# A change to a kernel

A Trainium2 kernel in Tile. Each change is traced through the code before it is run; then its result is given, and at the end why.

## The inputs

From the reference program:

~~~python
D_MODEL = 1024
BATCH = 1
SEQ = 256
DEPTH = 4
N_MIXERS = 3
D_FF = 2816
EPS = 1e-6
GDN_HEADS = 8
GDN_DK = 128
GDN_DV = 128
GDN_CONV = 4
GDN_CHUNK = 64
SC_WIDTH = 3
NSA_HEADS = 16
NSA_KV_HEADS = 4
NSA_GROUP = NSA_HEADS // NSA_KV_HEADS
NSA_DH = 64
CMP_BLOCK = 32
CMP_STRIDE = 16
CMP_HIDDEN = 256
SLC_BLOCK = 64
SLC_TOPK = 16
N_LOCAL = 2
WINDOW = 512
NSA_Q_BLOCK = 32
ROPE_THETA = 10000.0
NEG = -1e30
FORCE = 1e9
N_GDN = (DEPTH + 2) // 3
N_SC = (DEPTH + 1) // 3
N_NSA = DEPTH // 3
kernel_name = "hybrid_gdn_shortconv_nsa_macaron"
~~~

The reference program's inputs, by name, type and shape:

~~~text
x: float32 [1, 256, 1024]
positions: int32 [1, 256]
ffn_norm: float32 [4, 2, 1024]
ffn_w_gate_up: float32 [4, 2, 1024, 5632]
ffn_w_down: float32 [4, 2, 2816, 1024]
mixer_norm: float32 [4, 1024]
gdn_w_in: float32 [2, 1024, 4112]
gdn_conv_w: float32 [2, 4, 3072]
gdn_A_log: float32 [2, 8]
gdn_dt_bias: float32 [2, 8]
gdn_out_norm: float32 [2, 128]
gdn_w_out: float32 [2, 1024, 1024]
sc_w_in: float32 [1, 1024, 3072]
sc_conv_w: float32 [1, 3, 1024]
sc_w_out: float32 [1, 1024, 1024]
nsa_w_in: float32 [1, 1024, 2608]
nsa_q_norm: float32 [1, 64]
nsa_k_norm: float32 [1, 3, 64]
nsa_cmp_pe: float32 [1, 2, 32, 64]
nsa_cmp_w1: float32 [1, 2, 2048, 256]
nsa_cmp_b1: float32 [1, 2, 256]
nsa_cmp_w2: float32 [1, 2, 256, 64]
nsa_cmp_b2: float32 [1, 2, 64]
nsa_w_out: float32 [1, 1024, 1024]
~~~

## The kernel

This version passes the check below. Parts that the changes do not touch are left out, as marked.

~~~python
from contextlib import ExitStack
import concourse.bass as bass
import concourse.tile as tile
from concourse import mybir
from concourse._compat import with_exitstack
F32 = mybir.dt.float32
F32R = mybir.dt.float32r
BF16 = mybir.dt.bfloat16
I32 = mybir.dt.int32
AF = mybir.ActivationFunctionType
OP = mybir.AluOpType
AX = mybir.AxisListType
D = 1024
S = 256
DFF = 2816
KT = D // 128
FT = DFF // 128
EPS = 1e-6
ROPE_THETA = 10000.0
PI, TWO_PI = 3.1415925, 6.283185307179586
TWO_PI_PARTS = (6.28125, 0.0019350051879882812, 3.0199159819e-07)
ROUND = 12582912.0
GELU = 0.7978845608028654
class Weights:
    ROOM, LOADS = 6, 4
    def __init__(self, tc, ctx):
        self.nc = tc.nc
        self.raw_pool = ctx.enter_context(tc.tile_pool(name="raw", bufs=self.LOADS))
        self.part_pool = ctx.enter_context(tc.tile_pool(name="parts", bufs=self.ROOM))
        self.srcs, self.halves, self.last, self.kept = [], [], {}, set()
        self.raw, self.parts = {}, {}
        self.loaded = self.high = self.low = self.retired = self.freed = 0
    def add(self, srcs, halves):
        first, piece = len(self.srcs), len(self.halves) // 2
        self.srcs += srcs
        for n, view in halves:
            self.last[first + n] = len(self.halves)
            self.halves.append((first + n, view))
        return list(range(piece, len(self.halves) // 2))
    def keep(self, srcs):
        first = len(self.srcs)
        self.srcs += srcs
        self.kept.update(range(first, len(self.srcs)))
        return list(range(first, len(self.srcs)))
    def plain(self, c):
        return self.raw[c]
    def release(self, c):
        self.kept.remove(c)
        self.last[c] = -1
        self.free()
    def free(self):
        while self.freed < self.loaded and self.freed not in self.kept and self.last[self.freed] < self.low:
            self.freed += 1
        self.load()
    @staticmethod
    def view(t, dims):
        n = 1
        for d in dims:
            n *= d
        names = "abc"[:len(dims)]
        return t[:, :n].rearrange(f"p ({' '.join(names)}) -> p {' '.join(names)}", **dict(zip(names, dims)))
    def load(self):
        while self.loaded < min(self.freed + self.LOADS, len(self.srcs)):
            src = self.srcs[self.loaded]
            raw = self.view(self.raw_pool.tile([128, 2048], F32, name="raw"), src.shape[1:])
            if len(src.shape) == 4:
                for b in range(src.shape[2]):
                    self.nc.sync.dma_start(raw[:, :, b], src[:, :, b])
            else:
                self.nc.sync.dma_start(raw, src)
            self.raw[self.loaded] = raw
            self.loaded += 1
    def half(self, g):
        c, view = self.halves[g]
        return view(self.raw[c])
    def hi(self):
        g = self.high
        if g >= len(self.halves) or g >= self.retired + self.ROOM or self.halves[g][0] >= self.loaded:
            return
        raw = self.half(g)
        self.parts[g] = [self.view(self.part_pool.tile([128, 1024], F32R, name=x), raw.shape[1:])
                         for x in ("whi", "wlo")]
        self.nc.scalar.activation(self.parts[g][0], raw, AF.Copy)
        self.high += 1
    def lo(self, engine=None):
        g = self.low
        if g >= self.high:
            return
        (engine or self.nc.vector).tensor_sub(self.parts[g][1], self.half(g), self.parts[g][0])
        self.low += 1
        self.free()
    def ahead(self, i):
        while self.high < min(2 * i + 2, len(self.halves), self.retired + self.ROOM):
            before = self.high
            self.hi()
            self.lo()
            if self.high == before:
                break
        while self.low < self.high:
            self.lo()
    def use(self, i):
        assert 2 * i + 2 <= min(len(self.halves), self.retired + self.ROOM)
        self.ahead(i)
        assert self.low >= 2 * i + 2
    def retire(self, i):
        self.retired = 2 * i + 2
    def part(self, i, k):
        n = self.parts[2 * i][0].shape[1]
        return [x[:, k % n] for x in self.parts[2 * i + k // n]]
@with_exitstack
def kernel_body(ctx, tc, plan, a, out):
    nc = tc.nc
    ctx.enter_context(tc.manual_schedule())
    const = ctx.enter_context(tc.tile_pool(name="const", bufs=1))
    big = ctx.enter_context(tc.tile_pool(name="big", bufs=1))
    work = ctx.enter_context(tc.tile_pool(name="work", bufs=2))
    psum = ctx.enter_context(tc.tile_pool(name="psum", bufs=1, space=bass.MemoryType.PSUM))
    W = Weights(tc, ctx)
    def bank(tag="acc"):
        return psum.tile([128, 512], F32, name=tag, tag=tag, bufs=4)
    def mid():
        return bank("mid")
    def b8(dt, name, shape=(KT, S)):
        return big.tile([128, *shape], dt, name=name, tag="b8", bufs=10)
    def t2(name, shape=(2, S), dt=F32):
        return work.tile([128, *shape], dt, name=name, tag="t2", bufs=8)
    def add_pairs(w):
        w = w.rearrange("(k p) (t n) -> p k t n", p=128, t=2)
        ids = []
        for c in range(0, w.shape[3], 256):
            ids += W.add([w[:, h:h + 4, :, c:c + 256] for h in (0, 4)],
                         [(h, lambda r, s=s: r[:, :, :, s * 128:(s + 1) * 128]) for s in range(2) for h in range(2)])
        return ids
    def add_rows(w, rows):
        w = w.rearrange("(k p) n -> p k n", p=128)
        ids = []
        for c in range(0, rows // 128, 2):
            ids += W.add([w[:, c:c + 2]], [(0, lambda r, s=s: r[:, s:s + 1]) for s in range(2)])
        return ids
    def add_cols(w, c0, n):
        w = w.rearrange("(k p) n -> p k n", p=128)
        ids = []
        for c in range(c0, c0 + n, 512):
            ids += W.add([w[:, h:h + 4, c:c + 512] for h in (0, 4)],
                         [(h, lambda r, s=s: r[:, :, s * 256:(s + 1) * 256]) for s in range(2) for h in range(2)])
        return ids
    def add_wide(w, c):
        w = w.rearrange("(k p) n -> p k n", p=128)
        return W.add([w[:, h:h + 4, c:c + 512] for h in (0, 4)],
                     [(h, lambda r, s=s: r[:, 2 * s:2 * s + 2]) for h in range(2) for s in range(2)])
    steps = []
    for kind, layer, i in plan:
        if kind == "ffn":
            steps.append((add_pairs(a["ffn_w_gate_up"][layer, i]), add_rows(a["ffn_w_down"][layer, i], DFF)))
        if kind == "gdn":
            w = a["gdn_w_in"][i]
            steps.append((add_pairs(w[:, :2 * D]), add_pairs(w[:, 2 * D:4 * D]), add_rows(a["gdn_w_out"][i], D)))
        if kind == "nsa":
            w = a["nsa_w_in"][i]
            w1 = a["nsa_cmp_w1"][i].rearrange("s (h m p) n -> s h p m n", h=2, p=128)
            steps.append((add_wide(w, 1536), add_cols(w, 1024, 512), add_wide(w, 2048), W.keep([w1[0, 0], w1[0, 1]]),
                          add_wide(w, 0), W.keep([w1[1, 0], w1[1, 1]]), add_wide(w, 512),
                          add_rows(a["nsa_w_out"][i], D)))
        if kind == "sc":
            w = a["sc_w_in"][i]
            steps.append((add_pairs(w[:, D:]), add_cols(w, 0, D), add_rows(a["sc_w_out"][i], D)))
    W.load()
    ij = const.tile([128, 128], I32, name="ij")
    nc.gpsimd.iota(ij, pattern=[[1, 128]], base=0, channel_multiplier=-1)
    ident = const.tile([128, 128], F32, name="ident")
    nc.vector.tensor_scalar(ident, ij, 0.0, None, op0=OP.is_equal)
    ones = const.tile([128, 128], F32, name="ones")
    nc.vector.memset(ones, 1.0)
    neghalf = const.tile([128, 16], F32, name="neghalf")
    nc.vector.memset(neghalf, -0.5)
    x = const.tile([128, KT, S], F32, name="x")
    xin = b8(F32, "xin", (2, D))
# ... lines 178 to 181 left out
    p = bank()
    nc.tensor.transpose(p[:, :96], norm_rows, ident[:96, :96])
    norms = const.tile([128, 96], F32, name="norms")
    nc.vector.tensor_copy(norms, p[:, :96])
    for k in range(0, KT, 2):
        p = bank().rearrange("p (k t) -> p k t", k=2)
        for kk in range(2):
            for t in range(2):
                nc.tensor.transpose(p[:, kk, t * 128:(t + 1) * 128],
                                    xin[:, t, (k + kk) * 128:(k + kk + 1) * 128], ident)
        nc.vector.tensor_copy(x[:, k:k + 2], p)
    class Normed:
        pass
    def norm_start():
        n = Normed()
        n.hi, n.lo = b8(F32R, "xhi"), b8(F32R, "xlo")
        n.sq = b8(F32, "sq")
        return n
    def norm_hi(n, k, col):
        for kk in (k, k + 1):
            nc.scalar.activation(n.hi[:, kk], x[:, kk], AF.Copy, scale=norms[:, col + kk:col + kk + 1])
        nc.scalar.activation(n.sq[:, k:k + 2], x[:, k:k + 2], AF.Square)
    def norm_lo(n, k, col):
        for kk in (k, k + 1):
            nc.vector.scalar_tensor_tensor(n.lo[:, kk], x[:, kk], norms[:, col + kk:col + kk + 1], n.hi[:, kk],
                                           op0=OP.mult, op1=OP.subtract)
    def norm_squares(n):
        for m in (4, 2, 1):
            nc.vector.tensor_add(n.sq[:, :m], n.sq[:, :m], n.sq[:, m:2 * m])
    def norm_sums(n):
        p = bank()
        for t in range(2):
            nc.tensor.matmul(p[:, t:t + 1], n.sq[:, 0, t * 128:(t + 1) * 128], ones[:, :1], start=True, stop=True)
        n.r = work.tile([128, 2], F32, name="rcol")
        nc.vector.tensor_scalar(n.r, p[:, :2], 1.0 / D, EPS, op0=OP.mult, op1=OP.add)
        nc.gpsimd.tensor_tensor(n.r, n.r, neghalf[:, :2], op=OP.pow)
    def norm_rows(n):
        dg = t2("dg", (2, 128))
        for t in range(2):
            nc.vector.tensor_scalar(dg[:, t], ident, n.r[:, t:t + 1], None, op0=OP.mult)
        p = bank()[:, :S]
        nc.tensor.matmul(p, ones, dg, start=True, stop=True)
        W.lo()
        n.rb = work.tile([128, S], F32, name="rb")
        nc.vector.tensor_copy(n.rb, p)
    def mm3(o, w, x, first, last):
        nc.tensor.matmul(o, w[0], x[0], start=first, stop=False, skip_group_check=True)
        nc.tensor.matmul(o, w[0], x[1], start=False, stop=False, skip_group_check=True)
        nc.tensor.matmul(o, w[1], x[0], start=False, stop=last, skip_group_check=True)
    def pair(tag="acc"):
        return bank(tag).rearrange("p (s t) -> p s t", s=2)
    def rest(steps):
        while True:
            try:
                next(steps)
            except StopIteration as end:
                return end.value
    def add_rows_steps(pieces, inputs, ktiles, scale, next_col):
        outs = [pair("mid") for _ in range(4)]
        nn = None
# ... lines 242 to 268 left out
    def add_rows_out(*args):
        return rest(add_rows_steps(*args))
    def two_cols(j, acc, ks, n):
        for k in ks:
            hi, lo = W.part(j, k)
            if len(hi.shape) == 2:
                hi, lo = (v.rearrange("p (s c) -> p s c", s=2) for v in (hi, lo))
            for s in range(2):
                mm3(acc[:, s], (hi[:, s], lo[:, s]), (n.hi[:, k], n.lo[:, k]), k == 0 and s == 0, k == KT - 1)
    def dense(j, n, between=None):
        acc = pair()
        W.use(j)
        two_cols(j, acc, range(4), n)
        if between:
            between()
        two_cols(j, acc, range(4, KT), n)
        W.retire(j)
        return acc
    def two_first(pieces, n):
        accs = [dense(pieces[0], n), pair()]
        W.use(pieces[1])
# ... lines 290 to 300 left out
        return accs
    def ffn(pieces, n, next_col, loads):
        gu, dn = pieces
        hh, hl = [], []
# ... lines 305 to 323 left out
        accs = two_first(gu, n)
# ... lines 325 to 332 left out
    sc_taps = const.tile([128, 24], F32, name="sc_taps")
    def sc_consts():
        sc_rows = t2("sc_rows", (128,))[:24]
        nc.gpsimd.dma_start(sc_rows, a["sc_conv_w"].rearrange("l w (k p) -> (l w k) p", p=128))
        p = bank()
        nc.tensor.transpose(p[:, :24], sc_rows, ident[:24, :24])
        nc.vector.tensor_copy(sc_taps, p[:, :24])
    def sc(pieces, n, next_col):
        cx, bs, outs = pieces
# ... lines 342 to 359 left out
        accs = two_first(cx, n)
        rb2 = work.tile([128, S], F32, name="rb2", bufs=1)
# ... lines 362 to 379 left out
    G = Gdn()
    dram = ctx.enter_context(tc.tile_pool(name="dram", bufs=1, space=bass.MemoryType.DRAM))
    def small(name, shape, dt=F32):
        return work.tile([128, *shape], dt, name=name, bufs=1)
    def gdn_masks():
# ... lines 385 to 389 left out
        def shifted(src, n, f):
            nc.vector.tensor_scalar(i, src, n, None, op0=OP.logical_shift_right)
            nc.vector.tensor_copy(f, i)
            nc.vector.tensor_scalar(o, i, 1, None, op0=OP.bitwise_and)
        def before(n, name):
            p, c, d = (ff[:, q] for q in range(3))
            m = const.tile([128, 128], F32, name=name)
            shifted(ic, n, c)
            shifted(ip, n, p)
            nc.vector.tensor_copy(m, o)
            nc.vector.tensor_sub(d, p, c)
            nc.vector.scalar_tensor_tensor(m, d, 1.0, m, op0=OP.is_equal, op1=OP.mult)
            return m, p
        G.half = const.tile([128, 8], F32, name="half")
        nc.vector.memset(G.half, 0.5)
        G.m1, p = before(5, "gm1")
        i32 = t2("i32", (8, 32), I32)
        nc.gpsimd.iota(i32, pattern=[[-4, 8], [1, 32]], base=0, channel_multiplier=0)
        G.eye32 = const.tile([128, 8, 32], F32, name="eye32")
        nc.vector.tensor_copy(G.eye32, i32)
        nc.vector.tensor_scalar(G.eye32, G.eye32, p[:, :1], None, op0=OP.is_equal)
        G.m2, _ = before(6, "gm2")
        G.tri = const.tile([128, 128], F32, name="tri")
        nc.vector.tensor_scalar(G.tri, ij, 0.0, None, op0=OP.is_ge)
        if not hasattr(G, "identb"):
            G.identb = const.tile([128, 128], BF16, name="identb")
            nc.vector.tensor_copy(G.identb, ident)
        G.neg = const.tile([128, 2, 128], BF16, name="trineg")
# ... lines 418 to 428 left out
        on = small("onorm", (1,))
# ... lines 430 to 441 left out
        g.on = small("onhalf", (1,))
        nc.vector.tensor_scalar(g.on, on, 0.5, None, op0=OP.mult)
# ... lines 444 to 493 left out
    def converted(k, engine=None):
        if k in (1, 3):
            W.hi()
        if k == 4:
            W.lo(engine)
        if k == 6:
            W.lo()
    def tiles(j, n, engine=None):
        acc = pair()
        W.use(j)
        for k in range(KT):
            if k:
                yield
            two_cols(j, acc, [k], n)
            converted(k, engine)
        W.retire(j)
        return [acc]
    class Dense:
        def __init__(self, work):
            self.tails, self.done = [], 0
            self.steps, self.finished = self.run(work), False
        def run(self, work):
            for products, tail in work:
                acc = yield from products
                self.tails.append(tail(acc))
                yield
            self.finished = True
        def pump(self):
            self.tails = [t for t in self.tails if next(t, self) is not self]
        def fill(self, steps):
            for _ in range(steps):
                next(self.steps, None)
                self.done += 1
                self.pump()
        def until(self, step):
            self.fill(max(0, step - self.done))
        def meet(self, condition):
            while not condition():
                self.fill(1)
            print("met", self.done)
        def products(self):
            for _ in self.steps:
                self.done += 1
                self.pump()
    def l2(name, shape=(2, S), dt=F32):
        return work.tile([128, *shape], dt, name=name, tag="l2", bufs=5)
    def wait(steps):
        for _ in range(steps):
            yield
    def conv_silu(t, taps, tiles, o):
        for s, m in enumerate(tiles):
            nc.scalar.activation(o[:, s], t[:, s], AF.Copy, scale=taps[:, 72 + m:73 + m])
        yield from wait(2)
        for s, m in enumerate(tiles):
            for j in (1, 2, 3):
                c = (3 - j) * 24 + m
                nc.vector.scalar_tensor_tensor(o[:, s, j:], t[:, s, :S - j], taps[:, c:c + 1], o[:, s, j:],
                                               op0=OP.mult, op1=OP.add)
        yield from wait(4)
        nc.scalar.activation(t, o, AF.Tanh, scale=0.5)
        yield from wait(2)
        nc.vector.scalar_tensor_tensor(o, t, 1.0, o, op0=OP.add, op1=OP.mult)
    def four(tag="mid"):
        return bank(tag).rearrange("p (x c) -> p x c", x=4)
    def gdn(pieces, n, next_col, g):
        qk, vg, outs = pieces
        ss = small("ss", (2, 4, 2, 2))
        cq = small("gcq", (2, 4, 2))
        QK, H = {}, []
# ... lines 563 to 569 left out
        def scaled(acc):
            while not hasattr(n, "rb"):
                yield
            t = t2("g_t")
            nc.vector.tensor_mul(t, acc, n.rb[:, None, :].to_broadcast([128, 2, S]))
            yield
            return t
        def head_in(h, acc):
            t = yield from scaled(acc)
            o = l2("g_qk")
            yield from conv_silu(t, g.taps, (h, 8 + h), o)
            yield from wait(3)
            QK[h] = o
        def head_mid(h):
# ... lines 584 to 613 left out
        def vg_in(m, acc):
# ... lines 615 to 619 left out
            yield from conv_silu(t[:, :1], g.taps, (16 + m,), o)
            yield from wait(3)
            p = bank()[:, :256].rearrange("p (t c) -> p t c", t=2)
            for t in range(2):
# ... lines 624 to 628 left out
        def lanes(q):
# ... lines 630 to 646 left out
            db = dram.tile([4, 8, 32, 32], F32, name="db", bufs=2)
            di = dram.tile([4, 8, 32, 32], F32, name="di", bufs=2)
# ... lines 649 to 656 left out
            X = t2("g_inv", (2, 8, 32))
            V, T = X[:, 0], X[:, 1].rearrange("p e c -> p (e c)")
            nc.gpsimd.tensor_copy(V, G.eye32)
            yield from wait(3)
            M = h.ivt
            flat = db.rearrange("b h e c -> (b h) (e c)")
            nc.sync.dma_start(M.rearrange("p x c -> p (x c)"),
                              bass.AP(tensor=flat.tensor, offset=flat.offset, ap=[[0, 4], [1024, 32], [1, 1024]]))
            yield from wait(6)
            M = M.rearrange("p x (y c) -> p (x y) c", c=32)
            for k in range(31):
# ... lines 668 to 674 left out
            for r in range(4):
                nc.sync.dma_start(di.rearrange("b h (i r) c -> (b h) r i c", r=4)[:, r], V[32 * r:32 * r + 32])
            yield from wait(4)
            for b in range(4):
                r = slice(32 * b, 32 * b + 32)
                nc.sync.dma_start(h.iv[r, :, r], di[b].rearrange("h e c -> e h c"))
            yield from wait(16 if q == 0 else 10)
            h.ready = True
        def merges(q, tag):
            h = H[q]
            iv, ivt = ([v[:, 4 * x:4 * x + 4] for x in range(2)] for v in (h.iv, h.ivt))
            B = [h.B[:, 4 * x:4 * x + 4] for x in range(2)]
# ... lines 687 to 712 left out
        def scan(q, tag):
            h = H[q]
            D = h.D.rearrange("p (e t) -> p e t", t=2)
            v = h.v.rearrange("p (e t) c -> p e t c", t=2)
            iv, wT = h.iv, h.ivt[:, :4]
            def every(f):
                p = four(tag)
                for e in range(4):
                    f(e, p[:, e])
                return p
# ... lines 723 to 731 left out
            def new(e, o):
                nc.tensor.matmul(o, iv[:, 2 * e + 1], v[:, e, 1], start=True, stop=False)
                nc.tensor.matmul(o, wT[:, e], h.S[:, e], start=False, stop=True)
# ... lines 735 to 737 left out
            def out(e, o):
                nc.tensor.matmul(o, h.qd[:, e], h.S[:, e], start=True, stop=False)
                nc.tensor.matmul(o, h.ga[:, e, 1, 0], v[:, e, 1], start=False, stop=True)
# ... lines 741 to 770 left out
        dense = Dense([(tiles(qk[h], n, nc.gpsimd if h > 1 else None), lambda acc, h=h: head_in(h, acc[0])) for h in range(8)]
                      + [(tiles(vg[m], n), lambda acc, m=m: vg_in(m, acc[0])) for m in range(8)])
# ... lines 773 to 779 left out
        for _, steps in zip(decays, (2, 11, 2)):
            dense.fill(steps)
        for h in range(8):
# ... lines 783 to 785 left out
            if h % 4 == 3:
                dense.tails.append(lanes(h // 4))
                dense.pump()
        def during(chain, steps):
            for _ in chain:
                dense.fill(steps)
# ... lines 792 to 794 left out
        def outputs(q, tag):
            s, f = scan(q, tag), [finish(q, t, tag) for t in range(2)]
            for stage in ((s,), (s,), (s, f[0]), (s, f[0]), (f[1], f[0]), (f[1],), (f[1],)):
                for x in stage:
                    next(x)
                yield
# ... lines 801 to 803 left out
        early = iter(range(15))
        def filled(steps):
            for _ in range(steps):
                if next(early, None) is not None:
                    next(rows)
# ... lines 809 to 811 left out
        for chain, steps in ((merges(1, "acc"), 1), (outputs(1, "acc"), 1)):
# ... lines 813 to 815 left out
    def rows_of(dst, src):
        nc.gpsimd.dma_start(dst, bass.AP(tensor=src.tensor, offset=src.offset, ap=[[0, 128], [1, dst.shape[1]]]))
    def nsa_loads(g, i):
# ... lines 819 to 835 left out
        g.wg = [l2(x, (KT, 48), F32R) for x in ("wgh", "wgl")]
        nc.scalar.activation(g.wg[0], w, AF.Copy)
        nc.vector.tensor_sub(g.wg[1], w, g.wg[0])
        p = mid()
        nc.tensor.transpose(p[:, :32], rows[:32, 0], ident[:32, :32])
        nc.tensor.transpose(p[:, 32:36], rows[:4, 1], ident[:4, :4])
        g.pe = small("npe", (36,))
        nc.vector.tensor_copy(g.pe, p[:, :36])
        if not hasattr(G, "identb"):
            G.identb = const.tile([128, 128], BF16, name="identb")
            nc.vector.tensor_copy(G.identb, ident)
        g.neg = const.tile([128, 128], BF16, name="nneg")
        nc.vector.tensor_scalar(g.neg, ij, 0.0, -1e30, op0=OP.is_gt, op1=OP.mult)
# ... lines 849 to 857 left out
        T = l2("nang", (8, 32 * 2))
        inv = T[:, 0, :32]
        for f in range(32):
            nc.gpsimd.memset(inv[:, f:f + 1], 1.0 / ROPE_THETA ** (2 * f / 64))
        ang, n, v, sn, cs = (T[:, q].rearrange("p (t f) -> p t f", t=2) for q in range(1, 6))
        for t in range(2):
            nc.vector.tensor_scalar(ang[:, t], inv, pos[:, t:t + 1], None, op0=OP.mult)
# ... lines 865 to 871 left out
        nc.vector.tensor_scalar(cs, cs, -1.0, PI / 2, op0=OP.mult, op1=OP.add)
        nc.scalar.activation(sn, v, AF.Sin)
        nc.scalar.activation(cs, cs, AF.Sin)
        yield
        c = b8(F32, "nsa_c", (1792,))
        g.rope = c[:, :768].rearrange("p (q x t d) -> p q x t d", q=3, x=2, t=2)
        g.vc = c[:, 768:1792].rearrange("p (g x d) -> p g x d", g=4, x=4)
        for q, w in ((0, 0), (1, 2), (2, 3)):
            for h in range(2):
                own, other = (g.rows[:, w, None, 32 * x:32 * x + 32].to_broadcast([128, 2, 32]) for x in (h, 1 - h))
                f = slice(32 * h, 32 * h + 32)
                nc.vector.tensor_mul(g.rope[:, q, 0, :, f], cs, own)
                nc.vector.scalar_tensor_tensor(g.rope[:, q, 1, :, f], sn, 2.0 * h - 1.0, other,
                                               op0=OP.mult, op1=OP.mult)
        nc.vector.tensor_mul(g.rows[:, 1], g.rows[:, 1], g.rows[:, 0])
        nc.gpsimd.memset(g.vc, 0.0)
    def wide(js, n, engine=None):
        accs = [bank(), bank()]
        for q, j in enumerate(js):
            W.use(j)
            for kk in range(4):
                k = 4 * q + kk
                wh, wl = W.part(j, kk)
                for t in range(2):
                    if k or t:
                        yield
                    xh, xl = (v[:, k, t * 128:(t + 1) * 128] for v in (n.hi, n.lo))
                    nc.tensor.matmul(accs[t], xh, wh, start=k == 0, stop=False)
                    nc.tensor.matmul(accs[t], xh, wl, start=False, stop=False)
                    nc.tensor.matmul(accs[t], xl, wh, start=False, stop=k == KT - 1)
                    converted(2 * kk + t, engine)
            W.retire(j)
        return accs
    def nsa(pieces, n, next_col, g):
        sel, cc, win, w1k, q0, w1v, q1, outs = pieces
        ready = set()
        gates = small("ngates", (2, 16, 3))
        r2 = small("nr2", (2,))
        def gate_products():
            p = bank()[:48, :S]
            for k in range(KT):
                if k:
                    yield
                mm3(p, [v[:, k] for v in g.wg], (n.hi[:, k], n.lo[:, k]), k == 0, k == KT - 1)
            return p
        def gates_in(acc):
            c = t2("gate_rows", (S,))[:48]
            nc.scalar.activation(c, acc, AF.Copy)
            rh = small("nrh", (2,))
            nc.vector.tensor_scalar(rh, n.r, 0.5, None, op0=OP.mult)
            nc.vector.scalar_tensor_tensor(r2, n.r, 1.0 / 64, n.r, op0=OP.mult, op1=OP.mult)
            yield from wait(2)
            p = mid()[:, :96].rearrange("p (t c) -> p t c", t=2)
            for t in range(2):
                nc.tensor.transpose(p[:, t], c[:, t * 128:(t + 1) * 128], ident[:48, :48])
            yield
            for t in range(2):
                nc.scalar.activation(gates[:, t], p[:, t].rearrange("p (h x) -> p h x", x=3), AF.Tanh,
                                     scale=rh[:, t:t + 1])
            yield
            nc.vector.tensor_scalar(gates, gates, 0.5, 0.5, op0=OP.mult, op1=OP.add)
        kv2 = b8(F32, "kv2", (2, 4, S))
        blk = [l2("blk", (8, 4, 15)) for _ in range(2)]
        def cc_in(s, acc):
            while not hasattr(n, "rb"):
                yield
            ev = t2("ev")
            nc.vector.tensor_mul(ev, acc, n.rb[:, None, :].to_broadcast([128, 2, S]))
            yield from wait(2)
            nc.gpsimd.dma_start(kv2[:64, s, 1::2], ev[64:])
            nc.gpsimd.dma_start(kv2[64:, s, 0::2, :S - 1], ev[:64, :, 1:])
            nc.scalar.activation(kv2[:64, s, 0::2], ev[:64], AF.Copy)
            nc.scalar.activation(kv2[64:, s, 1::2, :S - 1], ev[64:, :, 1:], AF.Copy)
            yield from wait(8 if s == 0 else 10)
            while s and "blk" not in ready:
                yield
            for h in range(2):
                src = kv2[:, s, :, 16 * h:16 * h + 240].rearrange("p g (c m l) -> p g c m l", c=15, l=2)[..., 0]
                pe = g.pe[:, None, 16 * s + 8 * h:16 * s + 8 * h + 8].to_broadcast([128, 15, 8])
                for q in range(4):
                    nc.vector.tensor_add(blk[h][:, :, q].rearrange("p m c -> p c m"), src[:, q], pe)
                yield
            ready.add(("blk", s))
        def compress(s, ws):
            ph = mid()[:, :128].rearrange("p (x c) -> p x c", x=2)
            for h in range(2):
                w1 = W.plain(ws[h])
                for x in range(2):
                    if h + x:
                        yield
                    for m in range(8):
                        nc.tensor.matmul(ph[:, x, :60], w1[:, m, x * 128:(x + 1) * 128],
                                         blk[h][:, m].rearrange("p g c -> p (g c)"), start=h + x + m == 0,
                                         stop=h == 1 and m == 7, skip_group_check=True)
                W.release(ws[h])
            ready.add("blk")
            return ph
        hk = small("nhk", (2, 60))
        kc2 = small("nkc2", (4, 2, 16))
        def compressed(s, ph):
            z = t2("cz", (4, 2, 60))
            v, u, w = z[:, 0], z[:, 1], z[:, 2]
            for x in range(2):
                nc.vector.tensor_scalar(v[:, x], ph[:, x, :60], g.pe[:, 32 + 2 * s + x:33 + 2 * s + x], None, op0=OP.add)
            nc.vector.tensor_mul(u, v, v)
            nc.vector.tensor_scalar(u, u, 0.044715, 1.0, op0=OP.mult, op1=OP.add)
            nc.vector.tensor_mul(u, u, v)
            yield
            nc.scalar.activation(w, u, AF.Tanh, scale=GELU)
            yield from wait(2)
            if s == 0:
                nc.vector.scalar_tensor_tensor(hk, w, 1.0, v, op0=OP.add, op1=OP.mult)
                yield from wait(2)
                p = mid()
                for x in range(2):
                    nc.tensor.matmul(p[:60, :64], hk[:, x], g.w2[:, 0, x], start=x == 0, stop=x == 1)
                yield
                kc = t2("kc", (2, 64))[:60]
                nc.vector.scalar_tensor_tensor(kc[:, 0], p[:60, :64], 0.5, g.rows[:60, 4], op0=OP.mult, op1=OP.add)
                yield
                ms = small("ncms", (1,))[:60]
                nc.scalar.activation(kc[:, 1], kc[:, 0], AF.Square, accum_out=ms)
                yield
                nc.vector.tensor_scalar(ms, ms, 1.0 / 64, EPS, op0=OP.mult, op1=OP.add)
                nc.gpsimd.tensor_tensor(ms, ms, neghalf[:60, :1], op=OP.pow)
                yield from wait(2)
                nc.vector.scalar_tensor_tensor(kc[:, 1], kc[:, 0], ms, g.rows[:60, 1], op0=OP.mult, op1=OP.mult)
                nc.vector.tensor_copy(kc[:, 0], kc[:, 1])
                nc.vector.memset(kc2, 0.0)
                yield from wait(2)
                p = mid()
                nc.tensor.transpose(p[:, :60], kc, ident[:60, :60])
                yield
                for x in range(2):
                    r = slice(64 * x, 64 * x + 64)
                    nc.vector.tensor_copy(kc2[r, :, x, :15], p[r, :60].rearrange("p (g c) -> p g c", c=15))
            else:
                nc.vector.scalar_tensor_tensor(w, w, 1.0, v, op0=OP.add, op1=OP.mult)
                hv = []
                for x in range(2):
                    hv.append(t2("hv", (4, 4, 32)))
                    nc.gpsimd.memset(hv[x], 0.0)
                    h = w[:, x].rearrange("p (g c) -> p g c", c=15)[:, :, None]
                    nc.vector.tensor_copy(hv[x][..., :15], h.to_broadcast([128, 4, 4, 15]))
                yield from wait(2)
                p = mid()[:, :256].rearrange("p (g d) -> p g d", g=4)
                for h in range(4):
                    for x in range(2):
                        nc.tensor.matmul(p[:, h], hv[x][:, h].rearrange("p a c -> p (a c)"), g.w2[:, 1, x],
                                         start=x == 0, stop=x == 1)
                yield
                for x in range(4):
                    r = slice(32 * x, 32 * x + 32)
                    nc.vector.scalar_tensor_tensor(g.vc[r, :, x], p[r], 0.5,
                                                   g.rows[r, 5, None, :].to_broadcast([32, 4, 64]),
                                                   op0=OP.mult, op1=OP.add)
            ready.add(("compressed", s))
        kv = b8(F32, "kv", (2, 2, 512))
        kr = small("nkr", (2, 2, 4))
        kT = [b8(F32R, x, (2, 4, S)) for x in ("kTh", "kTl")]
        def root(r, t, scale):
            nc.vector.tensor_scalar(r, r, r2[:, t:t + 1], EPS, op0=OP.mult, op1=OP.add)
            flat = r if len(r.shape) == 2 else r.rearrange("p a b -> p (a b)")
            nc.gpsimd.tensor_tensor(flat, flat, neghalf[:, :flat.shape[1]], op=OP.pow)
            yield from wait(3)
            nc.vector.tensor_scalar(r, r, n.r[:, t:t + 1], scale, op0=OP.mult, op1=OP.mult)
        def rotate(src, cos, sin, shape):
            c, b = t2("rot_c", shape[1:]), t2("rot_s", shape[1:])
            nc.vector.tensor_mul(c, src, cos.to_broadcast(shape))
            half = [*shape[:-1], 32]
            for h in range(2):
                f, o = slice(32 * h, 32 * h + 32), slice(32 - 32 * h, 64 - 32 * h)
                nc.vector.tensor_mul(b[..., f], src[..., o], sin[..., f].to_broadcast(half))
            return c, b
        def twice(x):
            return x[:, :, None, :].to_broadcast([128, 4, 2, 64])
        def branch_in(br, accs):
            for t in range(2):
                nc.scalar.activation(kv[:, t, br, :256], accs[t][:, :256], AF.Copy)
                nc.scalar.activation(kv[:, t, br, 256:], accs[t][:, 256:], AF.Copy, scale=n.r[:, t:t + 1])
                sq = t2("ksq", (4, 64))
                nc.scalar.activation(sq, accs[t][:, :256].rearrange("p (g d) -> p g d", d=64), AF.Square)
                yield from wait(2)
                nc.vector.tensor_reduce(kr[:, t, br], sq, axis=AX.X, op=OP.add)
                yield
            while br == 0:
                if ("kr", 1) in ready:
                    return
                yield
            for t in range(2):
                yield from root(kr[:, t], t, 1.0)
                x = kv[:, t, :, :256].rearrange("p b (g d) -> p b g d", d=64)
                y, b = rotate(x, g.rope[:, 1:, 0, t, None, :], g.rope[:, 1:, 1, t, None, :], [128, 2, 4, 64])
                nc.vector.tensor_add(y, y, b)
                for b in range(2):
                    d = t2("kdup", (4, 2, 64))
                    nc.vector.tensor_mul(d, twice(y[:, b]),
                                         kr[:, t, b, :, None, None].to_broadcast([128, 4, 2, 64]))
                    yield from wait(2)
                    p = four()
                    for h in range(4):
                        nc.tensor.transpose(p[:, h], d[:, h], ident)
                    yield
                    c = slice(t * 128, (t + 1) * 128)
                    nc.scalar.activation(kT[0][:, b, :, c], p, AF.Copy)
                    yield
                    nc.vector.tensor_sub(kT[1][:, b, :, c], p, kT[0][:, b, :, c])
            ready.add(("kr", 1))
        Q = {}
        def queries_in(b, accs):
            f = Q[b] = Gdn()
            f.qr = b8(F32R, "qr", (8, S))
            qs = b8(F32, "qs", (2048,))
            f.qs = qs[:, :1024].rearrange("p (g t) -> p g t", t=S)
            f.pc = qs[:, 1024:1536].rearrange("p (t g c) -> p t g c", t=2, g=2)
            for t in range(2):
                c = slice(t * 128, (t + 1) * 128)
                x = accs[t].rearrange("p (h d) -> p h d", d=64)
                sq = t2("qsq", (8, 64))
                nc.scalar.activation(sq, x, AF.Square)
                yield
                r = work.tile([128, 8], F32, name="nqr")
                nc.vector.tensor_reduce(r, sq, axis=AX.X, op=OP.add)
                yield from root(r, t, 0.125)
                q = t2("qs", (8, 64))
                nc.vector.tensor_mul(q, x, r[:, :, None].to_broadcast([128, 8, 64]))
                y, sn = rotate(q, g.rope[:, 0, 0, t, None, :], g.rope[:, 0, 1, t, None, :], [128, 8, 64])
                yield from wait(2)
                p = four()
                for h in range(4):
                    nc.tensor.transpose(p[:, h], q[:, 2 * h:2 * h + 2], ident)
                yield
                nc.scalar.activation(f.qs[:, :, c], p, AF.Copy)
                for m in (0, 4):
                    d = t2("qdup", (4, 2, 64))
                    nc.vector.tensor_add(d, twice(y[:, m:m + 4]), twice(sn[:, m:m + 4]))
                    yield from wait(2)
                    p = four()
                    for h in range(4):
                        nc.tensor.transpose(p[:, h], d[:, h], ident)
                    yield
                    nc.scalar.activation(f.qr[:, m:m + 4, c], p, AF.Copy)
                    yield
                    nc.vector.tensor_sub(f.qr[64:, m:m + 4, c], p[64:], f.qr[64:, m:m + 4, c])
            ready.add(("queries", b))
            while ("compressed", 1) not in ready or ("compressed", 0) not in ready:
                yield
            for t in range(2):
                yield from compressed_weights(b, t)
            ready.add(("pc", b))
        def compressed_weights(b, t):
            f = Q[b]
            p = mid()[:, :128].rearrange("p (h c) -> p h c", c=16)
            for i in range(4):
                nc.tensor.matmul(p[:, 2 * i:2 * i + 2], f.qs[:, i, t * 128:(t + 1) * 128], kc2[:, 2 * b + i // 2],
                                 start=True, stop=True)
            s = t2("cs", (8, 16))
            yield
            nc.vector.tensor_add(s, p, g.cneg[:, t, None, :].to_broadcast([128, 8, 16]))
            m = work.tile([128, 8], F32, name="ncm")
            nc.vector.tensor_reduce(m, s, axis=AX.X, op=OP.max)
            nc.vector.tensor_sub(s, s, m[:, :, None].to_broadcast([128, 8, 16]))
            pc = t2("pc", (8, 32))
            nc.gpsimd.memset(pc, 0.0)
            yield
            nc.scalar.activation(s, s, AF.Exp)
            yield
            nc.vector.tensor_reduce(m, s, axis=AX.X, op=OP.add)
            nc.vector.reciprocal(m, m)
            nc.vector.scalar_tensor_tensor(m, gates[:, t, 8 * b:8 * b + 8, 0], g.any[:, t:t + 1], m,
                                           op0=OP.mult, op1=OP.mult)
            nc.vector.tensor_mul(pc[:, :, :16], s, m[:, :, None].to_broadcast([128, 8, 16]))
            yield from wait(2)
            p = mid()[:, :256].rearrange("p (g c) -> p g c", g=2)
            for h in range(2):
                nc.tensor.transpose(p[:, h], pc[:, 4 * h:4 * h + 4], ident)
            yield
            nc.scalar.activation(f.pc[:, t], p, AF.Copy)
        def cc_item(s):
            return tiles(cc[s], n), lambda acc: cc_in(s, acc[0])
        dense = Dense([(wide(sel, n, nc.gpsimd), lambda accs: branch_in(0, accs)), cc_item(0),
                       (gate_products(), gates_in), cc_item(1),
                       (wide(win, n, nc.gpsimd), lambda accs: branch_in(1, accs)),
                       (compress(0, w1k), lambda ph: compressed(0, ph)),
                       (wide(q0, n, nc.gpsimd), lambda accs: queries_in(0, accs)),
                       (compress(1, w1v), lambda ph: compressed(1, ph)),
                       (wide(q1, n, nc.gpsimd), lambda accs: queries_in(1, accs))])
        dense.fill(10)
        norm_sums(n)
        dense.fill(2)
        norm_rows(n)
        dense.meet(lambda: ("queries", 0) in ready and ("kr", 1) in ready)
        z = []
        items = [(h, t, x) for h in range(4) for t in range(2) for x in range(4)]
        P, PT, PO = {}, {}, {}
        tag = "mid"
        def scores(h, t, x):
            nk = 128 * (t + 1)
            p = pair(tag)
            q = Q[h // 2].qr[:, 4 * (h % 2) + x, t * 128:(t + 1) * 128]
            nc.tensor.matmul(p[:, :, :nk], q, kT[0][:, :, h, :nk], start=True, stop=False, skip_group_check=True)
            nc.tensor.matmul(p[:, :, :nk], q, kT[1][:, :, h, :nk], start=False, stop=False, skip_group_check=True)
            nc.tensor.matmul(p[:, :, nk - 128:nk], G.identb, g.neg[:, None, :].to_broadcast([128, 2, 128]),
                             start=False, stop=True, skip_group_check=True)
            nm, sm = work.tile([128, 2], F32, name="nnm", bufs=4), work.tile([128, 2], F32, name="nsm", bufs=4)
            nc.vector.tensor_reduce(nm, p[:, :, :nk], axis=AX.X, op=OP.max, negate=True)
            e = P[h, t, x] = t2("np")
            for b in range(2):
                nc.scalar.activation(e[:, b, :nk], p[:, b, :nk], AF.Exp, bias=nm[:, b:b + 1],
                                     accum_out=sm[:, b:b + 1])
            yield
            nc.vector.reciprocal(sm, sm)
            nc.vector.tensor_mul(sm, sm, gates[:, t, 4 * h + x, 1:])
            for b in range(2):
                nc.vector.tensor_scalar(e[:, b, :nk], e[:, b, :nk], sm[:, b:b + 1], None, op0=OP.mult)
        def turned(h, t, x):
            e = P.pop((h, t, x))
            pt = bank(tag).rearrange("p (b k c) -> p b k c", b=2, k=2)
            for b in range(2):
                for k in range(t + 1):
                    nc.tensor.transpose(pt[:, b, k], e[:, b, k * 128:(k + 1) * 128], ident)
            o = PT[h, t, x] = t2("npt", (2, 2, 128))
            if x % 2:
                nc.vector.tensor_copy(o[:, :, :t + 1], pt[:, :, :t + 1])
            else:
                nc.scalar.activation(o[:, :, :t + 1], pt[:, :, :t + 1], AF.Copy)
        def values(h, t, x):
            if (t, x) == (0, 0):
                PO[h] = pair()
            c = slice(t * 128, (t + 1) * 128)
            if x % 2 == 0:
                nc.tensor.matmul(PO[h][:, x // 2, c], g.vc[:, h, x:x + 2], Q[h // 2].pc[:, t, h % 2],
                                 start=t + x == 0, stop=False, skip_group_check=True)
            o = PO[h][64 * (x % 2):64 * (x % 2) + 64, x // 2, c]
            pt = PT.pop((h, t, x))
            for b in range(2):
                for k in range(t + 1):
                    nc.tensor.matmul(o, kv[:, k, b, 256 + 64 * h:320 + 64 * h], pt[:, b, k], start=False,
                                     stop=b == 1 and k == t, skip_group_check=True)
            if (t, x) == (1, 3):
                if not z:
                    z.extend((b8(F32R, "nzh"), b8(F32R, "nzl")))
                hs = slice(2 * h, 2 * h + 2)
                nc.scalar.activation(z[0][:, hs], PO[h], AF.Copy)
                nc.vector.tensor_sub(z[1][:, hs], PO[h], z[0][:, hs])
        rows = add_rows_steps(outs, lambda k: (z[0][:, k], z[1][:, k]), KT, 1.0, next_col)
        taken = 0
        running = []
        for q in range(len(items) + 3):
            if q == 16:
                dense.meet(lambda: ("queries", 1) in ready)
            if q == 19:
                dense.meet(lambda: not dense.tails)
                tag = "acc"
            if q == 3:
                dense.meet(lambda: ("pc", 0) in ready)
            if q < len(items):
                running.append(scores(*items[q]))
                next(running[-1])
            if 1 <= q <= len(items):
                next(running.pop(0), None)
            if 2 <= q < len(items) + 2:
                turned(*items[q - 2])
            if 3 <= q:
                values(*items[q - 3])
            if dense.tails or not dense.finished:
                dense.fill(2)
            elif tag == "acc" and taken < 8 * ((q - 4) // 8):
                next(rows)
                taken += 1
        return rest(rows)
    cols = []
    for kind, layer, i in plan:
        cols.append((layer * 2 + i) * 8 if kind == "ffn" else 64 + layer * 8)
    cols.append(None)
    n = norm_start()
    for k in range(0, KT, 2):
        norm_hi(n, k, cols[0])
        norm_lo(n, k, cols[0])
    norm_squares(n)
    W.ahead(2)
    def loads_of(kind, i):
        return gdn_loads(g, i) if kind == "gdn" else nsa_loads(g, i) if kind == "nsa" else iter(())
    g = Gdn()
    rest(loads_of(plan[0][0], plan[0][2]))
    for q, (kind, layer, i) in enumerate(plan):
        if kind == "ffn":
            then = (plan[q + 1:q + 2] or plan[:1])[0]
            n = ffn(steps[q], n, cols[q + 1], loads_of(then[0], then[2]))
        if kind == "gdn":
            n = gdn(steps[q], n, cols[q + 1], g)
        if kind == "nsa":
            n = nsa(steps[q], n, cols[q + 1], g)
        if kind == "sc":
            n = sc(steps[q], n, cols[q + 1])
    for t in range(2):
        for h in range(2):
            p = bank()
            for k in range(4):
                nc.tensor.transpose(p[:, k * 128:(k + 1) * 128], x[:, 4 * h + k, t * 128:(t + 1) * 128], ident)
            o = t2("o", (512,))
            nc.vector.tensor_copy(o, p)
            nc.sync.dma_start(out[0, t * 128:(t + 1) * 128, h * 512:(h + 1) * 512], o)
PLAN = [("ffn", 0, 0), ("gdn", 0, 0), ("ffn", 0, 1),
# ... lines 1276 to 1278 left out
_INS = ["x", "positions", "ffn_norm", "ffn_w_gate_up", "ffn_w_down", "mixer_norm",
# ... lines 1280 to 1283 left out
_OUTS = [((1, 256, 1024), "float32")]
def build(inputs, plan=PLAN):
    import numpy as _np
    import concourse.bacc as _bacc
    import concourse.tile as _tile
    from concourse import mybir as _mybir
    nc = _bacc.Bacc("TRN2", target_bir_lowering=False, num_devices=1)
    arrays, args = {}, {}
    for name in _INS:
        a = _np.ascontiguousarray(inputs[name])
        arrays[f"in_{name}_dram"] = a
        args[name] = nc.dram_tensor(f"in_{name}_dram", a.shape, _mybir.dt.from_np(a.dtype),
                                    kind="ExternalInput").ap()
    outs = [nc.dram_tensor(f"out_{i}_dram", shape, _mybir.dt.from_np(_np.dtype(dtype)),
                           kind="ExternalOutput").ap() for i, (shape, dtype) in enumerate(_OUTS)]
    with _tile.TileContext(nc) as tc:
        kernel_body(tc, plan, args, outs[0])
    return nc, arrays
def kernel(**inputs):
    from concourse.bass_utils import run_bass_kernel_spmd as _run
    nc, arrays = build(inputs)
    r = _run(nc, [arrays], core_ids=[0])
    return r.results[0]["out_0_dram"]
~~~

## The check

Each version is built for the chip and then run in the instruction-level simulator with its race detector on. The run must end, and the outputs must be finite and agree with the reference within bounds. A version can fail by a data race, a semaphore race, a deadlock, NaN or inf, wrong values, a read of memory that it has not written, or a refusal by the build. The simulator fills memory that was never written with NaN and refuses most reads of bytes that still belong to an earlier tile. Tile gives a tile its slot at its first write; tiles of one tag take their slots in the order in which the code first writes them, while other ready work may be reordered; a deadlock over slots is found when the kernel is built.

## Change 1, to the kernel above

~~~diff
--- before.py
+++ after.py
@@ -158,8 +158,8 @@
         if kind == "nsa":
             w = a["nsa_w_in"][i]
             w1 = a["nsa_cmp_w1"][i].rearrange("s (h m p) n -> s h p m n", h=2, p=128)
-            steps.append((add_wide(w, 1536), add_cols(w, 1024, 512), add_wide(w, 2048), W.keep([w1[0, 0], w1[0, 1]]),
-                          add_wide(w, 0), W.keep([w1[1, 0], w1[1, 1]]), add_wide(w, 512),
+            steps.append((add_wide(w, 1536), add_wide(w, 2048), add_wide(w, 0), add_cols(w, 1024, 512),
+                          W.keep([w1[0, 0], w1[0, 1]]), add_wide(w, 512), W.keep([w1[1, 0], w1[1, 1]]),
                           add_rows(a["nsa_w_out"][i], D)))
         if kind == "sc":
             w = a["sc_w_in"][i]
@@ -903,7 +903,7 @@
             W.retire(j)
         return accs
     def nsa(pieces, n, next_col, g):
-        sel, cc, win, w1k, q0, w1v, q1, outs = pieces
+        sel, win, q0, cc, w1k, q1, w1v, outs = pieces
         ready = set()
         gates = small("ngates", (2, 16, 3))
         r2 = small("nr2", (2,))
@@ -919,7 +919,6 @@
             nc.scalar.activation(c, acc, AF.Copy)
             rh = small("nrh", (2,))
             nc.vector.tensor_scalar(rh, n.r, 0.5, None, op0=OP.mult)
-            nc.vector.scalar_tensor_tensor(r2, n.r, 1.0 / 64, n.r, op0=OP.mult, op1=OP.mult)
             yield from wait(2)
             p = mid()[:, :96].rearrange("p (t c) -> p t c", t=2)
             for t in range(2):
@@ -953,6 +952,8 @@
                 yield
             ready.add(("blk", s))
         def compress(s, ws):
+            while ("blk", s) not in ready:
+                yield
             ph = mid()[:, :128].rearrange("p (x c) -> p x c", x=2)
             for h in range(2):
                 w1 = W.plain(ws[h])
@@ -1102,17 +1103,19 @@
                     nc.tensor.transpose(p[:, h], q[:, 2 * h:2 * h + 2], ident)
                 yield
                 nc.scalar.activation(f.qs[:, :, c], p, AF.Copy)
-                for m in (0, 4):
-                    d = t2("qdup", (4, 2, 64))
-                    nc.vector.tensor_add(d, twice(y[:, m:m + 4]), twice(sn[:, m:m + 4]))
-                    yield from wait(2)
+                nc.vector.tensor_add(y, y, sn)
+                d = [t2("qd", (4, 2, 64), F32R) for _ in range(2)]
+                for m in range(2):
+                    ym = y[:, 4 * m:4 * m + 4]
+                    nc.scalar.activation(d[m][:, :, 0], ym, AF.Copy)
+                    nc.vector.tensor_sub(d[m][:, :, 1], ym, d[m][:, :, 0])
+                yield from wait(3)
+                for m in range(2):
                     p = four()
                     for h in range(4):
-                        nc.tensor.transpose(p[:, h], d[:, h], ident)
+                        nc.tensor.transpose(p[:, h], d[m][:, h].bitcast(F32), ident)
                     yield
-                    nc.scalar.activation(f.qr[:, m:m + 4, c], p, AF.Copy)
-                    yield
-                    nc.vector.tensor_sub(f.qr[64:, m:m + 4, c], p[64:], f.qr[64:, m:m + 4, c])
+                    nc.scalar.activation(f.qr[:, 4 * m:4 * m + 4, c], p, AF.Copy)
             ready.add(("queries", b))
             while ("compressed", 1) not in ready or ("compressed", 0) not in ready:
                 yield
@@ -1149,21 +1152,24 @@
             nc.scalar.activation(f.pc[:, t], p, AF.Copy)
         def cc_item(s):
             return tiles(cc[s], n), lambda acc: cc_in(s, acc[0])
-        dense = Dense([(wide(sel, n, nc.gpsimd), lambda accs: branch_in(0, accs)), cc_item(0),
-                       (gate_products(), gates_in), cc_item(1),
+        dense = Dense([(wide(sel, n, nc.gpsimd), lambda accs: branch_in(0, accs)),
                        (wide(win, n, nc.gpsimd), lambda accs: branch_in(1, accs)),
+                       (wide(q0, n, nc.gpsimd), lambda accs: queries_in(0, accs)),
+                       (gate_products(), gates_in), cc_item(0), cc_item(1),
                        (compress(0, w1k), lambda ph: compressed(0, ph)),
-                       (wide(q0, n, nc.gpsimd), lambda accs: queries_in(0, accs)),
-                       (compress(1, w1v), lambda ph: compressed(1, ph)),
-                       (wide(q1, n, nc.gpsimd), lambda accs: queries_in(1, accs))])
+                       (wide(q1, n, nc.gpsimd), lambda accs: queries_in(1, accs)),
+                       (compress(1, w1v), lambda ph: compressed(1, ph))])
         dense.fill(10)
         norm_sums(n)
         dense.fill(2)
         norm_rows(n)
+        nc.vector.scalar_tensor_tensor(r2, n.r, 1.0 / 64, n.r, op0=OP.mult, op1=OP.mult)
         dense.meet(lambda: ("queries", 0) in ready and ("kr", 1) in ready)
         z = []
         items = [(h, t, x) for h in range(4) for t in range(2) for x in range(4)]
         P, PT, PO = {}, {}, {}
+        zero = small("zero", (1,), BF16)
+        nc.vector.memset(zero, 0.0)
         tag = "mid"
         def scores(h, t, x):
             nk = 128 * (t + 1)
@@ -1198,17 +1204,20 @@
         def values(h, t, x):
             if (t, x) == (0, 0):
                 PO[h] = pair()
+                nc.tensor.matmul(PO[h], G.identb, zero[:, :1, None].to_broadcast([128, 2, S]), start=True, stop=False,
+                                 skip_group_check=True)
             c = slice(t * 128, (t + 1) * 128)
-            if x % 2 == 0:
-                nc.tensor.matmul(PO[h][:, x // 2, c], g.vc[:, h, x:x + 2], Q[h // 2].pc[:, t, h % 2],
-                                 start=t + x == 0, stop=False, skip_group_check=True)
             o = PO[h][64 * (x % 2):64 * (x % 2) + 64, x // 2, c]
             pt = PT.pop((h, t, x))
             for b in range(2):
                 for k in range(t + 1):
                     nc.tensor.matmul(o, kv[:, k, b, 256 + 64 * h:320 + 64 * h], pt[:, b, k], start=False,
-                                     stop=b == 1 and k == t, skip_group_check=True)
+                                     stop=False, skip_group_check=True)
             if (t, x) == (1, 3):
+                for q in range(2):
+                    for y in range(2):
+                        nc.tensor.matmul(PO[h][:, y, q * 128:(q + 1) * 128], g.vc[:, h, 2 * y:2 * y + 2],
+                                         Q[h // 2].pc[:, q, h % 2], start=False, stop=True, skip_group_check=True)
                 if not z:
                     z.extend((b8(F32R, "nzh"), b8(F32R, "nzl")))
                 hs = slice(2 * h, 2 * h + 2)
@@ -1223,7 +1232,7 @@
             if q == 19:
                 dense.meet(lambda: not dense.tails)
                 tag = "acc"
-            if q == 3:
+            if q == 10:
                 dense.meet(lambda: ("pc", 0) in ready)
             if q < len(items):
                 running.append(scores(*items[q]))
@@ -1235,7 +1244,7 @@
             if 3 <= q:
                 values(*items[q - 3])
             if dense.tails or not dense.finished:
-                dense.fill(2)
+                dense.fill(3)
             elif tag == "acc" and taken < 8 * ((q - 4) // 8):
                 next(rows)
                 taken += 1
~~~

### Trace

1. The diff, hunk by hunk.
 - `steps.append`: the source order becomes sel, win, q0, cc, w1k (kept), q1, w1v (kept), outs. This touches the raw ring (4 slots) and the part ring (6).
 - `nsa` unpacking follows the new order.
 - `gates_in` loses the `r2` write, which moves after `norm_rows(n)`.
 - `compress` polls `("blk", s)`.
 - `queries_in` builds two F32R `qd` tiles (tag t2, 8 slots), transposes them through `bitcast(F32)`, and copies once into `f.qr`.
 - The Dense list is reordered. A bf16 `zero` tile appears.
 - `values` opens each PO bank with a zero matmul and adds the `pc` products last.
 - The `("pc", 0)` meet moves from q=3 to q=10, and `fill(2)` becomes `fill(3)`.

2. Weight order. Does consumption match the piece ids? Products run sel, win, q0, cc0, cc1, q1, then outs, and ids are issued in that order, so `retire` is monotonic. After cc converts, `freed` stops at w1k[0], because it is in `kept`, and `loaded` reaches w1k(2)+q1(2). Thus `W.use(q1[0])` finds its sources. Releasing w1k[0] and w1k[1] loads w1v[0] and w1v[1]. Once q1 converts, `freed` stops at w1v, with two outs sources loaded. `W.plain(ws[h])` in both compress calls finds its key. The slots w1v takes wait only on earlier work.

3. Dense step numbers. A wide takes 16 steps; tiles and gate products take 8 each. sel 1-16, win 17-32, q0 33-48, gates 49-56, cc0 57-64, cc1 65-72. A tail is first pumped in the step that appends it.

4. Is `r2` written before its first read? It is written after step 12. `root` first reads it in `branch_in(1)` at step 38. `n.r` is written at step 10. Closed.

5. Are `gates` written before `scores` reads them, now that gate products follow q0? `queries_in(0)` starts at 48 and takes 12 pumps per t: sq 1, root 3, rotation wait 2, transpose 1, split wait 3, two transposes 2. It sets ready at 48+24=72. `gates_in` starts at 56 and waits to 57; transposes at 58, tanh at 59, final scalar at 60. `branch_in(1)` runs root at 38-40, b=0 at 41-45, b=1 at 45-49, then t=1, and ends at 60. The meet ends at 72, after all three.

6. Do the polls terminate? `cc_in(0)`: ev 64, DMAs 66, adds 74 and 75, ready 76. `compress(0)` polls 73-76 and runs 77-80, then sets `"blk"`. `cc_in(1)`: ev 72, DMAs 74, adds 84 and 85, ready 86. q1 takes 81-96, compress(1) 97-100. `compressed(0)` ends at 93 and `compressed(1)` at 106. `queries_in(0)` resumes at 107 and sets `("pc", 0)` at 119. `queries_in(1)` runs 96-120, and its weights end at 132. No condition depends on a later loop iteration. The rewrite of `blk` at 84 follows the compress(0) reads in trace order.

7. acc banks, four in number. At 17-19 sel and win hold at most four. At 33-35 win and q0 hold at most four. q0's second bank lives to 64, beside the gate bank (to 56) or cc0. In the loop, PO[0] appears at q=3 (step 81), beside q1's two; the second of those is last read at 112. PO[1] appears at q=11. The peak fits.

8. mid banks. `scores` and `turned` read theirs within the call. `ph` lives 77-80 and 97-100; query, branch, gate and compressed transposes each live about one step. The count never reaches five.

9. t2 slots, eight in number; the two `qd` tiles are the new pressure. Between loop bodies three are live: two `np` and one `npt`. `scores` itself peaks at four. The q=10 meet starts after 72+30=102.
 - Step 103: `queries_in(1)` holds y, d0, d1 beside cz: 4+3=7. y is then dead, and `compressed(1)` holds cz, hv0, hv1 with d0, d1: 5+3=8.
 - Step 114: `queries_in(0)` writes cs and pc while q, y, sn live: 5+3=8.
 - Step 115: q is dead, `tensor_add(y, y, sn)` frees sn before d0: y, d0, d1, cs, pc: 5+3=8.
 - Step 100: q, y, sn, cz: 4+3=7.
 - After 119 all `qd` tiles are read; `compressed_weights(1, t)` adds two to a peak of four.
 The peak is exactly eight and never nine, so every slot has an earlier release.

10. b8 slots, ten. At 66: n.hi, n.lo, nsa_c, kv, kTh, kTl, qs0, qr0, kv2, nine. kv2 ends at 85 and n.hi, n.lo at 96. qs1 and qr1 start from 103. At q=10, nzh and nzl join nsa_c, kv, kTh, kTl and four query tiles: ten. Fits. The place where `add_rows_steps` opens the next norm is left out, but the limit on `next(rows)` is not edited.

11. l2: wgh and wgl live to step 56; blk0 and blk1 first come at 74. With five slots nothing grows.

12. New query split. `d[m][:, :, 0]` is [128,4,64], rounded hi; `[:, :, 1]` is y minus hi. Transposing [128,2,64] puts hi on rows 0-63 and lo on 64-127, the layout the old subtraction gave. The F32 identity matches the bitcast operand, p is F32 as before, and rounding already-rounded values into `f.qr` changes nothing. y already includes sn before both halves read it.

13. PO accumulation. Could a partial sum be overwritten or left out? The zero matmul covers [128,2,256], the whole 2 KiB bank on all quadrants, with `start=True`. The Trainium skill (PSUM page) says such a matmul clears the bank's bits and sets those of its columns; later `start=False` writes therefore add to 0. Its rhs [128,1,1] broadcast has 512 columns, within the limit, and `nc.vector.memset(zero, 0.0)` precedes it. The four final products cover y=0,1 and q=0,1 once each, pairing `vc[2y:2y+2]` with the old x=0,2. The inner `q` is local to `values`.

14. Is `pc` ready? h=0 reaches (1,3) at q=10, after the meet. h=2 does at q=26, after the q=19 meet, which requires the tails to be empty. `qr` for h=2 is needed at q=16, behind its own meet. `g.vc` is complete at 106.

15. At tag change (q=19) the tails are empty, so mid is free for `add_rows_steps`; acc then carries scores, turned and one PO at a time. The lifetime of PO is as before.

16. Weighing. No missing writer, circular poll or slot overflow was found. The riskiest new access is the write of `hv[1]` at step 103 and of the `qd` pair at 115, which bring t2 to exactly eight; the reads of y and sn before the next allocation close it. The remaining risk is a builder objection to the bitcast or a miscounted lifetime. The forecast is a pass.

Verdict before the run: it passes the check (chance of passing: 84 in 100).

### Result

The version passed the check.

## Why change 1 passed

A near version deadlocked:

~~~text
DeadlockException: Deadlock detected!
Tile raw_16272 (needed by I-16273, InstDMACopy from kernel.py::68) is waiting for a slot of tag 'raw' (without tag= or offset=, a tile's tag is its name) of pool 'raw' (bufs=4); all of that tag's slots are held by raw_15507, raw_15525, raw_15527, raw_15530.
Tile qd_15703 (needed by I-15710, InstTensorCopy from kernel.py::1111) is waiting for a slot of tag 't2' of pool 'work' (bufs=8); all of that tag's slots are held by cs_15687, np_15554, np_15604, npt_15616, pc_15692, qd_15702, qhi_15708, rot_c_15676.
If the tiles on a line above must be live at the same time, raise bufs= for their tag or give some of them another tag.
[cut]
~~~

From that version to this one:

~~~diff
--- before.py
+++ after.py
@@ -920,5 +920,4 @@
             rh = small("nrh", (2,))
             nc.vector.tensor_scalar(rh, n.r, 0.5, None, op0=OP.mult)
-            nc.vector.scalar_tensor_tensor(r2, n.r, 1.0 / 64, n.r, op0=OP.mult, op1=OP.mult)
             yield from wait(2)
             p = mid()[:, :96].rearrange("p (t c) -> p t c", t=2)
@@ -954,4 +953,6 @@
             ready.add(("blk", s))
         def compress(s, ws):
+            while ("blk", s) not in ready:
+                yield
             ph = mid()[:, :128].rearrange("p (x c) -> p x c", x=2)
             for h in range(2):
@@ -1104,16 +1105,14 @@
                 nc.scalar.activation(f.qs[:, :, c], p, AF.Copy)
                 nc.vector.tensor_add(y, y, sn)
-                d = [t2("qd", (4, 2, 64)) for _ in range(2)]
+                d = [t2("qd", (4, 2, 64), F32R) for _ in range(2)]
                 for m in range(2):
                     ym = y[:, 4 * m:4 * m + 4]
-                    hi = t2("qhi", (4, 64), F32R)
-                    nc.scalar.activation(hi, ym, AF.Copy)
-                    nc.gpsimd.tensor_copy(d[m][:, :, 0], hi)
-                    nc.vector.tensor_sub(d[m][:, :, 1], ym, hi)
+                    nc.scalar.activation(d[m][:, :, 0], ym, AF.Copy)
+                    nc.vector.tensor_sub(d[m][:, :, 1], ym, d[m][:, :, 0])
                 yield from wait(3)
                 for m in range(2):
                     p = four()
                     for h in range(4):
-                        nc.tensor.transpose(p[:, h], d[m][:, h], ident)
+                        nc.tensor.transpose(p[:, h], d[m][:, h].bitcast(F32), ident)
                     yield
                     nc.scalar.activation(f.qr[:, 4 * m:4 * m + 4, c], p, AF.Copy)
@@ -1165,4 +1164,5 @@
         dense.fill(2)
         norm_rows(n)
+        nc.vector.scalar_tensor_tensor(r2, n.r, 1.0 / 64, n.r, op0=OP.mult, op1=OP.mult)
         dense.meet(lambda: ("queries", 0) in ready and ("kr", 1) in ready)
         z = []
~~~

The tightest place is tag `t2`, with eight slots. `queries_in(1)` splits its second half at dense step 115. The loop then holds two `np` and one `npt`, and `compressed_weights(0, 1)` holds `cs` and `pc`. After `nc.vector.tensor_add(y, y, sn)`, the rotated `y` (`rot_c`) is live too. The two `qd` tiles bring the count to exactly eight. `nc.scalar.activation(d[m][:, :, 0], ym, AF.Copy)` keeps it there, because the rounded half goes straight into the F32R `qd` tile with no staging tile.

The near version first wrote `hi = t2("qhi", (4, 64), F32R)` and copied it into `d[m]`. Its message lists `cs`, `np`, `np`, `npt`, `pc`, `qd_15702`, `qhi_15708` and `rot_c` as holders, and `qd_15703` as the ninth. The `qhi` slot is freed only after the copy and subtraction that need `qd_15703`, so the cycle closes. The wait on `raw_16272` is likely a consequence. The rule comes from the message: a tile needs a free slot of its tag at its first write.

The same diff also moves `r2` ahead of `root` (step 38, against 56 in `gates_in`) and makes `compress` wait for `("blk", s)`. What their absence would do is not run, since the build stopped first.

The trace in hindsight. The forecast was right. Step 9 decided it: "y, d0, d1, cs, pc: 5+3=8" is the message's holder list with `qhi_15708` exchanged for the second `qd`. Recounting gives the same values: `r2` read at 38, `("blk", 0)` at 76, `("compressed", 1)` at 106, `("pc", 0)` at 119, and ten `b8` tiles at q=10. Step 8 asserts "never reaches five" without a full count, and step 10 leaves the next norm's tiles to omitted lines; the build finding no slot cycle settles that neither deadlocks, though not the counts themselves. The pass also settles the builder's view of the `bitcast` doubted in step 16. It settles nothing about the chip.

To carry over. When reordered coroutines share a tag, list the tiles live at each first write across all of them, and count any staging tile that is released only after the next tile of that tag is written.
